# A change to a kernel

A Trainium2 kernel in Tile. Each change is traced through the code before it is run; then its result is given, and at the end why.

## The inputs

From the reference program:

~~~python
D_MODEL = 1024
BATCH = 1
SEQ = 512
DEPTH = 1
HEAD_DIM = 64
N_Q_HEADS = 8
N_KV_HEADS = 2
GQA_GROUP = N_Q_HEADS // N_KV_HEADS
D_ATTN = N_Q_HEADS * HEAD_DIM
D_KV = N_KV_HEADS * HEAD_DIM
N_CONV_GROUPS = 8
D_CONV = D_MODEL - D_ATTN
D_MIX = D_ATTN + D_CONV
D_IN = D_ATTN + 2 * D_KV + 3 * D_CONV
WINDOW = 128
BLOCK = 128
CONV_WIDTH = 3
D_FF = 2816
ROPE_THETA = 10000.0
EPS = 1e-6
N_MOD = 6
DEPTH_2 = 2
N_MIXERS = 2
CHUNK = 64
RMS_EPS = 1e-6
RWKV_HEAD = 64
RWKV_HEADS = D_MODEL // RWKV_HEAD
DECAY_LORA = max(32, int(round(1.8 * D_MODEL ** 0.5 / 32)) * 32)
A_LORA = max(32, int(round(1.8 * D_MODEL ** 0.5 / 32)) * 32)
GATE_LORA = max(32, int(round(0.6 * D_MODEL ** 0.8 / 32)) * 32)
GN_EPS = 64e-5
N_SHIFT_MIX = 6
SGU_BLOCK = 128
D_SGU = D_MODEL
SGU_GROUPS = 8
SGU_GROUP_DIM = D_SGU // SGU_GROUPS
LN_EPS = 1e-5
D_FF_2 = -(-8 * D_MODEL // (3 * 256)) * 256
N_A = (DEPTH_2 + 1) // N_MIXERS + (0 if N_MIXERS == 2 else 0)
N_B = DEPTH_2 // N_MIXERS
def setup_inputs(seed=0):
    out = dict(first_inputs(seed))
    for name, value in second_inputs(seed + 1).items():
        if name != "x":
            out[name + "_2"] = value
    return out
def setup_inputs(seed=0):
    import zlib
    import numpy as np
    out = dict(_drawn_inputs(seed))
    spreads = {}
    factors = {'attn_sinks': 3.502, 'ffn_conv_b': 6.948, 'sgu_b_in_2': 4.075, 'sgu_ln_b_2': 7.987}
    for name, (base, spread) in spreads.items():
        noise = np.random.default_rng([zlib.crc32(name.encode()), seed]).standard_normal(out[name].shape)
        drawn = base * np.exp(spread * noise) if base else spread * noise
        out[name] = __import__('jax').numpy.asarray(drawn.astype(out[name].dtype))
    for name, factor in factors.items():
        out[name] = (out[name] * factor).astype(out[name].dtype)
    return out
~~~

## The kernel

This version passes the check below. Parts that the changes do not touch are left out, as marked.

~~~python
import math
from collections import deque
from contextlib import ExitStack
import numpy as np
import concourse.bass as bass
import concourse.tile as tile
from concourse import mybir
F32 = mybir.dt.float32
F32R = mybir.dt.float32r
I32 = mybir.dt.int32
AF = mybir.ActivationFunctionType
ALU = mybir.AluOpType
AX = mybir.AxisListType
P = 128
T = 512
NB = 4
D = 1024
KD = 8
FF = 2816
RE = math.exp(-0.5)
TWO_PI = 2.0 * math.pi
def _round_bits(v, bits):
    m, e = math.frexp(v)
    return math.ldexp(round(m * (1 << bits)) / (1 << bits), e)
# ... lines 25 to 28 left out
NBIG = 16
NCH = 3
AHEAD = 1
YG = 12
MAGIC = 1.5 * 2.0**23
C_ID = 0
C_INV = 128
C_SEL = 136
C_MRW = 144
C_MAT = C_MRW + 384
C_LEV = C_MAT + 256
C_BD = C_LEV + 128
C_END = C_BD + 128
# ... lines 42 to 63 left out
ROWS = [
# ... lines 65 to 69 left out
COL = {}
NCOL = 0
# ... lines 72 to 74 left out
def build(ctx, tc, I, out):
    nc = tc.nc
    V, S, G, TE = nc.vector, nc.scalar, nc.gpsimd, nc.tensor
    cst = ctx.enter_context(tc.tile_pool(name="cst", bufs=1))
    hxp = ctx.enter_context(tc.tile_pool(name="hxp", bufs=8))
    midp = ctx.enter_context(tc.tile_pool(name="midp", bufs=1))
    padp = ctx.enter_context(tc.tile_pool(name="padp", bufs=8))
    sml = ctx.enter_context(tc.tile_pool(name="sml", bufs=6))
    reg = {}
    def open_psum(sizes):
        if "psum" in reg:
            reg["psum"].close()
        x = ExitStack()
        reg["psum"] = x
        for tag, bufs in sizes.items():
            reg[tag] = x.enter_context(tc.tile_pool(name=f"ps_{tag}", bufs=bufs, space=bass.MemoryType.PSUM, reuse_waits="tile"))
    ctx.callback(lambda: reg["psum"].close())
    open_psum({"mm": 4, "sm": 3, "pq": 1})
    def PT(tag, name, shape=None):
        return reg[tag].tile(shape or [P, T], F32, tag=tag, name=name)
    def HX(name):
        return hxp.tile([P, T], F32, tag="hx", name=name)
    def open_region(name, nbig, raw=4, hl=5, wp=True):
        x = ExitStack()
        reg["x"] = x
        reg["big"] = x.enter_context(tc.tile_pool(name=f"big{name}", bufs=nbig, reuse_waits="tile"))
        if wp:
            open_wp(name, raw, hl)
    def open_wp(name, raw=4, hl=5):
        reg["wp"] = reg["x"].enter_context(tc.tile_pool(name=f"wp{name}", bufs=hl, reuse_waits="tile"))
        reg["raw"] = raw
    ctx.callback(lambda: reg["x"].close())
    open_region("a", NBIG, raw=3)
    def open_side(name):
        if "side" in reg:
            reg.pop("side").close()
        if name:
            reg["side"] = ExitStack()
            reg["sp"] = reg["side"].enter_context(tc.tile_pool(name=name, bufs=1, side="right", reuse_waits="tile"))
    ctx.callback(lambda: open_side(None))
    open_side("sda")
    def TS(tag, bufs, name, dt=F32, shape=None):
        return reg["sp"].tile(shape or [P, T], dt, tag=tag, name=name, bufs=bufs)
    def T2(name, dt=F32, shape=None):
        return reg["big"].tile(shape or [P, T], dt, tag="t", name=name)
    def TX(tag, bufs, name, dt=F32, shape=None):
        return reg["big"].tile(shape or [P, T], dt, tag=tag, name=name, bufs=bufs)
    def PM(name, shape=None):
        return PT("mm", name, shape)
    def PS(name, shape=None):
        return PT("sm", name, shape)
    def PQ(name, shape=None):
        return PT("pq", name, shape)
    def small(name, n, bufs=None):
        return sml.tile([P, n], F32, tag=f"s{n}", name=name)
    colsf = cst.tile([P, NCOL], F32, name="cols")
    nc.sync.dma_start(out=colsf, in_=I["cols"])
    con = cst.tile([P, C_END], F32, name="con")
# ... lines 133 to 136 left out
    ones = cst.tile([P, P], F32, name="ones")
    V.memset(ones, 1.0)
    mhalf = cst.tile([P, 8], F32, name="mhalf")
    V.memset(mhalf, -0.5)
    xk = []
    for b in range(NB):
        row = []
        for c in range(2):
            t_ = HX(f"x{b}{c}")
            nc.sync.dma_start(out=t_, in_=I["x"][b * P : (b + 1) * P, c * 512 : (c + 1) * 512])
            row.append(t_)
        xk.append(row)
    cact = cst.tile([P, 8], F32, name="cact")
    S.activation(out=cact, in_=colsf[:, COL["c"] : COL["c"] + 8], func=AF.Silu)
    def col(name, i=0):
        o = COL[name] + i
        return colsf[:, o : o + 1]
    def split(src, name):
        hi = T2(name + "h", F32R)
        lo = T2(name + "l", F32R)
        S.copy(hi, src)
        V.tensor_tensor(out=lo, in0=src, in1=hi, op=ALU.subtract)
        return hi, lo
    def wchunk(W, k0, nk, c0, ncol, name, rows=P, off=0):
        raw = reg["wp"].tile([P, nk, ncol], F32, tag="raw", name=name + "r", bufs=reg["raw"])
        w = max(ncol, P)
        hi = reg["wp"].tile([P, nk, w], F32R, tag="hi", name=name + "h")
        lo = reg["wp"].tile([P, nk, w], F32R, tag="lo", name=name + "l")
        if rows == P:
            src = W[k0 * P : (k0 + nk) * P, c0 : c0 + ncol].rearrange("(k p) c -> p k c", p=P)
            nc.sync.dma_start(out=raw, in_=src)
        else:
            nc.sync.dma_start(out=raw[:rows, 0, :], in_=W[k0 : k0 + rows, c0 : c0 + ncol])
        if w > ncol:
            for z in (hi, lo):
# ... lines 172 to 175 left out
        cs = slice(off, off + ncol)
        S.copy(hi[:rows, :, cs], raw[:rows])
        V.tensor_tensor(out=lo[:rows, :, cs], in0=raw[:rows], in1=hi[:rows, :, cs], op=ALU.subtract)
        return hi, lo
    def dense(hs, W, c0, name, ncol=256, k0=0, swap=False):
        nk = len(hs)
        nm = max(1, ncol // P)
        if swap:
            pss = [PM(f"{name}p{m}", [P, 2, 256]) for m in range(2)]
        else:
            pss = [PM(f"{name}p{m}") for m in range(nm)]
        if swap:
# ... lines 188 to 210 left out
    HALF = (slice(0, 256), slice(256, 512))
    def dense_multi(specs, post, name, halves=False, pre=None):
# ... lines 213 to 231 left out
        if halves:
            for sl in HALF:
                for i in range(len(specs)):
                    for kc in range(0, nk, 4):
                        block(i, kc, sl)
        else:
            for kc in range(0, nk, 4):
                if pre:
# ... lines 240 to 242 left out
    def rpow(v, name, n=NB):
        r = small(name, n)
        G.tensor_tensor(out=r, in0=v, in1=mhalf[:, :n], op=ALU.pow)
        return r
    def mean_pow(s0, s1, d, eps, name, n=1):
        v = small(name + "v", n)
        V.tensor_tensor(out=v, in0=s0, in1=s1, op=ALU.add)
        V.tensor_scalar(out=v, in0=v, scalar1=1.0 / d, scalar2=eps, op0=ALU.mult, op1=ALU.add)
        return rpow(v, name + "r", n)
    def square_sum(src, acc):
        junk = TX("junk", 1, "junk")
        S.activation(out=junk, in_=src, func=AF.Square, accum_out=acc)
    def diag(r, name):
        t_ = sml.tile([P, P], F32, tag="diag", name=name, bufs=4)
        V.tensor_scalar(out=t_, in0=ident, scalar1=r, scalar2=None, op0=ALU.mult)
        return t_
    def to_features(src, ds, blocks, evac, name):
        w = len(blocks) * P
        sl = slice(blocks[0] * P, blocks[0] * P + w)
        for kp in range(4):
            ps = PS(f"{name}{kp}", [P, 2, 256])
            for j in range(2):
                k = 2 * kp + j
                for i, b in enumerate(blocks):
                    TE.matmul(ps[:, j, i * P : (i + 1) * P], src[b][k // 4][:, (k % 4) * P : (k % 4 + 1) * P], ds[b], start=True, stop=True)
            for j in range(2):
                evac(2 * kp + j, ps[:, j, :w], sl)
    def produce(fs, W, k0, post, name, last=False, pre=None):
        nk = len(fs)
        nw = W.shape[0] // P
        for c in range(2):
            pss = [PM(f"{name}{c}p{b}") for b in range(NB)]
            ws = {}
            for blocks in ((0,), (1,), (2,), (3,)) if last and c else (range(NB),):
                for kc in range(0, nk, 2):
                    n = min(2, nk - kc)
# ... lines 279 to 293 left out
    def bcast(r, name, w=NB):
        R = PS(name, [P, w * P])
        for b in range(w):
            TE.matmul(R[:, b * P : (b + 1) * P], r[:, b : b + 1].to_broadcast([P, P]), ident, start=True, stop=True)
        return R
    def mod_row(i, name):
        o = []
        for c in range(2):
            R = bcast(modT[:, i * 8 + c * 4 : i * 8 + c * 4 + 4], f"{name}{c}")
            t_ = TA(f"{name}row{c}")
            S.copy(t_, R)
            o.append(t_)
        return o
    def rowb(ap, name, alloc=T2):
        o = [alloc(f"{name}{q}") for q in range(2)]
        for q in range(2):
            nc.scalar.dma_start(out=o[q], in_=ap[q * 512 : (q + 1) * 512].unsqueeze(0).to_broadcast([P, 512]))
        return o
    def mmacc(acc, src, first):
        if first:
            S.activation(out=acc, in_=src, func=AF.Square)
        else:
            sq = TS("cq", 2, "sq")
            S.activation(out=sq, in_=src, func=AF.Square)
            G.tensor_tensor(out=acc, in0=acc, in1=sq, op=ALU.add)
    def rstd(acc, d, eps, name):
        ps = PS(name + "s", [P, NB])
        for b in range(NB):
            TE.matmul(ps[:, b : b + 1], acc[:, b * P : (b + 1) * P], ones[:, 0:1], start=True, stop=True)
        v = small(name + "v", NB)
        V.tensor_scalar(out=v, in0=ps, scalar1=1.0 / d, scalar2=eps, op0=ALU.mult, op1=ALU.add)
        return rpow(v, name + "r")
    modT = cst.tile([P, 48], F32, name="modT")
    ada = I["ada_w"]
    def TA(name, shape=None):
        return reg["big"].tile(shape or [P, T], F32, tag="ada", name=name, bufs=8)
    def ada_chunk(g, pe=0):
        ps = PQ(f"psada{g}", [P, 2])
        raws = []
        for kk in range(4):
            raw = TA(f"ada{g}_{kk}", [P, 2, 256])
            nc.sync.dma_start(out=raw, in_=ada[kk * 256 : (kk + 1) * 256, g * 256 : (g + 1) * 256].rearrange("(k p) c -> p k c", p=P))
            raws.append(raw)
        va = reg["big"].tile([P, 256], F32, tag="adav", name=f"adav{g}", bufs=2)
        for k in range(KD - pe):
            src, ck = raws[k // 2][:, k % 2, :], cact[:, k : k + 1]
            if k == 0:
                V.tensor_scalar(out=va, in0=src, scalar1=ck, scalar2=None, op0=ALU.mult)
            else:
                V.scalar_tensor_tensor(out=va, in0=src, scalar=ck, in1=va, op0=ALU.mult, op1=ALU.add)
        for q in range(2):
# ... lines 345 to 350 left out
    def mod(i, k):
        return modT[:, i * 8 + k : i * 8 + k + 1]
    gs1 = cst.tile([P, 8], F32, name="gs1")
    gs2 = cst.tile([P, 8], F32, name="gs2")
# ... lines 355 to 365 left out
        t_ = TS("A", 8, f"xn{k}")
        S.copy(t_, ps)
        xn.append(t_)
    def affine_split(src, s, sh, hi, lo, eng, name):
        t_ = TS(*reg["at"], name)[:, : src.shape[-1]]
        S.activation(out=hi, in_=src, func=AF.Identity, scale=s, bias=sh)
        V.tensor_scalar(out=t_, in0=src, scalar1=s, scalar2=sh, op0=ALU.mult, op1=ALU.add)
        eng.tensor_tensor(out=lo, in0=t_, in1=hi, op=ALU.subtract)
    reg["at"] = ("ptx", 2)
    hs = []
    for q in range(4):
# ... lines 377 to 380 left out
        for k in range(2 * q, 2 * q + 2):
            hi, lo = T2(f"h1_{k}h", F32R), T2(f"h1_{k}l", F32R)
            affine_split(xn[k], gs1[:, k : k + 1], mod(SH1, k), hi, lo, G if k % 2 else V, f"h1_{k}t")
            hs.append((hi, lo))
    ang, n_, t_, u_ = [TS("rope", 4, f"rope{i}") for i in range(4)]
# ... lines 386 to 417 left out
    def kvq_post(i, m, ps, sl):
        if i:
            qT[m] = rope(ps, col("b_in", m), f"q{m}")
        elif m:
            S.activation(out=vT, in_=ps, func=AF.Identity, bias=col("b_in", 5))
        else:
            kvp.append(rope(ps, col("b_in", 4), "k", 0.125))
    vT = TS("ptx", 2, "vT")
# ... lines 426 to 429 left out
        t_ = TS("kd", 3, f"kd{g}")
# ... lines 431 to 438 left out
    sinkb = cst.tile([P, 8], F32, name="sinkb")
    nc.scalar.dma_start(out=sinkb, in_=I["attn_sinks"].to_broadcast([P, 8]))
    nsink = cst.tile([P, 8], F32, name="nsink")
    V.tensor_scalar(out=nsink, in0=sinkb, scalar1=-1.0, scalar2=None, op0=ALU.mult)
    amask = con[:, C_MAT : C_MAT + 256]
    ssa = cst.tile([P, 2, NB], F32, name="ssa")
    yat = [TS("A", 8, f"yat{n}", shape=[P, 8, 64]) for n in range(NB)]
    def attn_scores(n, g):
        nk = 256 if n else 128
        mx = small(f"mx{n}{g}", 4)
        mk = amask[:, 256 - nk : 256].unsqueeze(1).to_broadcast([P, 2, nk])
# ... lines 450 to 492 left out
    def attn_start():
        if units:
            flight.append(attn_scores(*units.pop(0)))
    def attn_step():
        if flight:
            attn_pv(*flight.pop(0))
            attn_start()
    def pad_tile(name, npad):
        t_ = padp.tile([P, 516], F32, tag="pad", name=name)
        if npad:
            G.memset(t_[:, 0:npad], 0.0)
        return t_
# ... lines 505 to 508 left out
    def q_post(i, m, ps, sl):
        qT[2 + m] = rope(ps, col("b_in", 2 + m), f"q{2 + m}")
    dense_multi([(hs, w_in, 256, 0)], q_post, "q1")
    later = list(range(8, 20))
    def ada_two():
        for _ in range(2):
            if later:
                ada_chunk(later.pop(0))
    for cg in range(2):
# ... lines 518 to 521 left out
        for m in range(2):
            t_ = pad_tile(f"gb{cg}{m}", 0)[:, 0:T]
            S.activation(out=t_, in_=pss[m], func=AF.Identity, bias=col("b_in", 6 + 2 * cg + m))
            gbt.append(t_)
# ... lines 526 to 529 left out
        for m in range(2):
            j = 2 * cg + m
            pt = pad_tile(f"cp{j}", 2)
            V.scalar_tensor_tensor(out=pt[:, 2 : 2 + T], in0=pss[m], scalar=col("b_in", 14 + j), in1=gbt[m], op0=ALU.add, op1=ALU.mult)
            t_ = TS("A", 8, f"cv{j}")
# ... lines 535 to 550 left out
    def mix_norm(kc):
        if kc == 0:
            R = bcast(rstd(cacc, 512, 1e-6, "rc"), "Rc")
# ... lines 554 to 571 left out
    def two_sums(name):
        t_ = cst.tile([P, NB, 2], F32, name=name)
        return t_
# ... lines 575 to 579 left out
    def wo_post(b, c, ps):
        t_ = TS("wot", 2, "wot")
        V.tensor_tensor(out=t_, in0=ps, in1=g1row[c], op=ALU.mult)
        (V if c else G).tensor_tensor(out=xk[b][c], in0=xk[b][c], in1=t_, op=ALU.add)
        square_sum(xk[b][c], sx1[:, b, c : c + 1])
        if c == 0:
            return
        ds1[b] = diag(mean_pow(sx1[:, b, 0:1], sx1[:, b, 1:2], D, 1e-6, f"n2{b}"), f"n2d{b}")
        if b % 2:
            to_features(xk, ds1, (b - 1, b), lambda k, ps, sl: affine_split(ps, gs2[:, k : k + 1], mod(SH2, k), hs[k][0][:, sl], hs[k][1][:, sl], G if k % 2 else V, f"h2_{k}t"), f"n2t{b}")
    produce(ysp, I["w_o"], 4, wo_post, "wo", last=True, pre=lambda kc: mix_norm(kc) if kc in (0, 4) else None)
    FSPLIT = [(0, 8), (8, 16), (16, 22)]
    def ffn(hs, Wg, go, Wu, uo, Wd, act, post, name, mid=None):
        for hf, (f0, f1) in enumerate(FSPLIT):
            fs = []
            for f in range(f0, f1, 2):
                gt = []
                def ev(i, m, ps, sl):
                    if sl.stop < T:
                        return
                    if i == 0:
                        gt.append(act(ps, f + m))
                    else:
                        V.tensor_tensor(out=gt[m], in0=ps, in1=gt[m], op=ALU.mult)
                        fs.append(split(gt[m], f"{name}f{f + m}"))
                if f == 0:
                    dense_multi([(hs, Wg, go, 0), (hs, Wu, uo, 0)], ev, f"{name}a", halves=True)
                else:
                    dense_multi([(hs, Wg, go + f * P, 0)], ev, f"{name}g{f}")
                    dense_multi([(hs, Wu, uo + f * P, 0)], lambda i, m, ps, sl: ev(1, m, ps, sl), f"{name}u{f}")
# ... lines 610 to 612 left out
    def act_conv(ps, f):
        gp = pad_tile(f"gp{f}", 2)
        S.copy(gp[:, 2 : 2 + T], ps)
        t_ = TS("gt", 4, f"gt{f}")
        V.tensor_scalar(out=t_, in0=gp[:, 2 : 2 + T], scalar1=col("ffn_conv_w", 44 + f), scalar2=col("ffn_conv_b", f), op0=ALU.mult, op1=ALU.add)
        V.scalar_tensor_tensor(out=t_, in0=gp[:, 1 : 1 + T], scalar=col("ffn_conv_w", 22 + f), in1=t_, op0=ALU.mult, op1=ALU.add)
        V.scalar_tensor_tensor(out=t_, in0=gp[:, 0:T], scalar=col("ffn_conv_w", f), in1=t_, op0=ALU.mult, op1=ALU.add)
        S.activation(out=t_, in_=t_, func=AF.Silu)
        return t_
    def act_silu(ps, f):
        t_ = T2(f"gs{f}")
        S.activation(out=t_, in_=ps, func=AF.Silu)
        return t_
    ng = lambda i, j, k: col("norm_gains_2", (i * 4 + j) * 8 + k)
    xdr = nc.dram_tensor("xspill", (NB, 2, P, 512), F32).ap()
    hp_ = []
    fgg = cst.tile([P, 8], F32, name="fgg")
    V.tensor_tensor(out=fgg, in0=colsf[:, COL["final_norm_g"] : COL["final_norm_g"] + 8], in1=colsf[:, COL["norm_gains_2"] : COL["norm_gains_2"] + 8], op=ALU.mult)
    omix = cst.tile([P, 48], F32, name="omix")
    V.tensor_scalar(out=omix, in0=colsf[:, COL["rwkv_mix_2"] : COL["rwkv_mix_2"] + 48], scalar1=-1.0, scalar2=1.0, op0=ALU.mult, op1=ALU.add)
    mk = []
    fgrow = rowb(I["final_norm_g"], "fg", TA)
    sxf, sxg = two_sums("sxf"), two_sums("sxg")
    dsf = {}
    g2row = []
    def mid1(f):
        if f < 8:
            ada_chunk(20 + f // 2)
        if f == 6:
            g2row.extend(mod_row(G2, "g2"))
    def hp_evac(k, ps, sl):
        if sl.start == 0:
            hp_.append(pad_tile(f"hp{k}", 1))
            mk.append((T2(f"mk{k}h", F32R), T2(f"mk{k}l", F32R)))
        S.activation(out=hp_[k][:, 1 + sl.start : 1 + sl.stop], in_=ps, func=AF.Copy, scale=fgg[:, k : k + 1])
        mix(1, k, TS("mxt", 2, f"mkt{k}"), *mk[k], G if k % 2 else V, sl)
    def mix(c, k, t_, hi, lo, eng, sl=slice(0, T)):
        i = c * 8 + k
        S.activation(out=t_[:, sl], in_=hp_[k][:, sl], func=AF.Copy, scale=col("rwkv_mix_2", i))
        V.scalar_tensor_tensor(out=t_[:, sl], in0=hp_[k][:, 1 + sl.start : 1 + sl.stop], scalar=omix[:, i : i + 1], in1=t_[:, sl], op0=ALU.mult, op1=ALU.add)
        S.copy(hi[:, sl], t_[:, sl])
        eng.tensor_tensor(out=lo[:, sl], in0=t_[:, sl], in1=hi[:, sl], op=ALU.subtract)
    def post1(hf, b, c, ps):
        t_ = TA("wdt")
        x = xk[b][c]
        last = hf == 2 and c
        V.tensor_tensor(out=t_, in0=ps, in1=g2row[c], op=ALU.mult)
        (V if last else G).tensor_tensor(out=x, in0=x, in1=t_, op=ALU.add)
        if hf < 2:
            return
        square_sum(x, sxf[:, b, c : c + 1])
        t_ = TA("xg")
        (V if last else G).tensor_tensor(out=t_, in0=x, in1=fgrow[c], op=ALU.mult)
        square_sum(t_, sxg[:, b, c : c + 1])
        if c == 0:
            return
        rf = mean_pow(sxf[:, b, 0:1], sxf[:, b, 1:2], D, 1e-6, f"rf{b}")
        v = small("rhv", 1)
        V.tensor_tensor(out=v, in0=sxg[:, b, 0:1], in1=sxg[:, b, 1:2], op=ALU.add)
        for _ in range(2):
            V.tensor_tensor(out=v, in0=v, in1=rf, op=ALU.mult)
        V.tensor_scalar(out=v, in0=v, scalar1=1.0 / D, scalar2=1e-6, op0=ALU.mult, op1=ALU.add)
        rh = rpow(v, f"rh{b}", 1)
        V.tensor_tensor(out=rh, in0=rh, in1=rf, op=ALU.mult)
        dsf[b] = diag(rh, f"rhd{b}")
        if b % 2:
            to_features(xk, dsf, (b - 1, b), hp_evac, f"hpt{b}")
        for q in range(2):
            t_ = TS("x2", 2, f"x2{b}{q}")
            V.scalar_tensor_tensor(out=t_, in0=xk[b][q], scalar=rf, in1=fgrow[q], op0=ALU.mult, op1=ALU.mult)
            nc.scalar.dma_start(out=xdr[b, q], in_=t_)
    ffn(hs, I["w_up"], 0, I["w_up"], FF, I["w_down"], act_conv, post1, "f1", mid=mid1)
    kdr = nc.dram_tensor("kspill", (KD, P, T), F32).ap()
    rdr = nc.dram_tensor("rspill", (KD, P, T), F32).ap()
    vdr = nc.dram_tensor("vspill", (P, NB, D), F32).ap()
    gdr = nc.dram_tensor("gspill", (KD, P, T), F32).ap()
    adr = nc.dram_tensor("arspill", (KD, 2, P, 2, 2, P), F32).ap()
    bdr = nc.dram_tensor("bespill", (KD, P, NB, P), F32).ap()
    hdr = nc.dram_tensor("khspill", (KD, P, NB, P), F32).ap()
    nds = nc.dram_tensor("n2spill", (KD, 2, NB, P + 1, P), F32).ap()
    ndr = nds[:, :, :, 0:P, :]
    BS = 32
    NBK = P // BS
    NP_ = 16 * NBK
    dtt = nc.dram_tensor("dt", (2, 2, 2 * NP_, BS, BS), F32).ap()
    wr = I["rwkv_w_rkv_2"]
    nka = cst.tile([P, 8], F32, name="nka")
    V.tensor_scalar(out=nka, in0=colsf[:, COL["rwkv_k_a_2"] : COL["rwkv_k_a_2"] + 8], scalar1=-0.5, scalar2=1.0, op0=ALU.mult, op1=ALU.add)
    half = {}
    for n_ in ("rwkv_w0_2", "rwkv_a0_2", "rwkv_k_a_2"):
        half[n_] = cst.tile([P, 8], F32, name="h" + n_)
        V.tensor_scalar(out=half[n_], in0=colsf[:, COL[n_] : COL[n_] + 8], scalar1=0.5, scalar2=None, op0=ALU.mult)
    rks = cst.tile([P, 8, 2], F32, name="rks")
    for a in range(2):
        V.tensor_scalar(out=rks[:, :, a], in0=colsf[:, COL["rwkv_r_k_2"] : COL["rwkv_r_k_2"] + 8], scalar1=con[:, C_SEL + a : C_SEL + a + 1], scalar2=None, op0=ALU.mult)
    mnegs = cst.tile([P, 64], F32, name="mnegs")
    bons = cst.tile([P, 64], F32, name="bons")
    facs = cst.tile([P, 32], F32, name="facs")
    mrw = con[:, C_MRW : C_MRW + 384]
    def v4(ap):
        return ap.rearrange("p (a b) -> p a b", a=NB)
    def spill(dst, k, ps, name):
        t_ = TS("ev", 2, name)
        S.copy(t_, ps)
        nc.scalar.dma_start(out=dst[k], in_=t_)
    dense_multi([(mk, wr[1], g * 256, 0) for g in range(2)], lambda i, m, ps, sl: spill(kdr, 2 * i + m, ps, f"rk{i}{m}") if sl.stop == T else None, "rk0", halves=True)
    for g in (2, 3):
        dense_multi([(mk, wr[1], g * 256, 0)], lambda i, m, ps, sl: spill(kdr, 2 * g + m, ps, f"rk{g}{m}"), f"rk{g}")
    def mixed(c, name, engs):
        o = []
        for k in range(KD):
            hi, lo = (TS("h2", 16, f"{name}{k}{z}", F32R) if c == 3 else T2(f"{name}{k}{z}", F32R) for z in "hl")
            mix(c, k, TS("mxt", 2, f"{name}{k}t"), hi, lo, engs[k % 2])
            o.append((hi, lo))
        return o
    pl = PM("plora")
    for q, (c, W) in enumerate(((3, I["rwkv_w1_2"]), (4, I["rwkv_a1_2"]))):
        m_ = mixed(c, "mw" if q == 0 else "ma", (V, G))
        for kc in (0, 4):
            wh, wl = wchunk(W, kc, 4, 0, 64, f"lo{q}{kc}", off=64 * q)
            for k in range(4):
                hh, hl = m_[kc + k]
                f, l = q == 0 and kc + k == 0, q == 1 and kc + k == KD - 1
                TE.matmul(pl, wl[:, k, :], hh, start=f, stop=False)
                TE.matmul(pl, wh[:, k, :], hl, start=False, stop=False)
                TE.matmul(pl, wh[:, k, :], hh, start=False, stop=l)
    t_ = TS("ev", 2, "lmid")
    S.activation(out=t_[0:64], in_=pl[0:64], func=AF.Tanh)
    S.copy(t_[64:128], pl[64:128])
    midh = midp.tile([P, T], F32R, name="midh")
    midl = midp.tile([P, T], F32R, name="midl")
    S.copy(midh, t_)
    V.tensor_tensor(out=midl, in0=t_, in1=midh, op=ALU.subtract)
    open_side(None)
    reg["x"].close()
    open_psum({"mm": 3, "pw": 2, "sb": 1, "lv": 2})
    lx = ExitStack()
    ivp = lx.enter_context(tc.tile_pool(name="ivp", bufs=1, reuse_waits="tile"))
    lvp = lx.enter_context(tc.tile_pool(name="lvp", bufs=1, reuse_waits="tile"))
    T32 = [[lvp.tile([P, NB, P], F32, name=f"T32_{q}{w}") for w in range(2)] for q in range(2)]
    Xt = [lvp.tile([P, NB, P], F32, name=f"Xt{q}") for q in range(2)]
    for q in range(2):
        V.tensor_copy(Xt[q], ident.unsqueeze(1).to_broadcast([P, NB, P]))
    bdm = con[:, C_BD : C_BD + P].rearrange("p (n t) -> p n t", n=NBK).unsqueeze(1).to_broadcast([P, NB, NBK, BS])
    mx_ = ExitStack()
    mxp = mx_.enter_context(tc.tile_pool(name="mxp", bufs=1, reuse_waits="tile"))
    reg["wp"] = mx_.enter_context(tc.tile_pool(name="wpb", bufs=2, reuse_waits="tile"))
    reg["raw"] = 2
    rx = ExitStack()
    prp = rx.enter_context(tc.tile_pool(name="prp", bufs=1, side="right", reuse_waits="tile"))
    def R2(pool, tag, name, bufs=1, dt=F32, shape=None):
        return pool.tile(shape or [P, T], dt, tag=tag, name=name, bufs=bufs)
    def mixed2(c, name, engs):
        o = []
        for k in range(KD):
            hi, lo = R2(mxp, "ms", f"{name}{k}h", 18, F32R), R2(mxp, "ms", f"{name}{k}l", 18, F32R)
            mix(c, k, R2(mxp, "mx", f"{name}{k}t", 2), hi, lo, engs[k % 2])
            o.append((hi, lo))
        return o
    lor = {}
    def lora_w(q):
        raw = HX(f"lwr{q}")
        hi, lo = R2(prp, "lwh", f"lwh{q}", dt=F32R), R2(prp, "lwl", f"lwl{q}", dt=F32R)
        nc.sync.dma_start(out=raw[0:64], in_=I["rwkv_w2_2"][:, q * 512 : (q + 1) * 512])
        nc.sync.dma_start(out=raw[64:128], in_=I["rwkv_a2_2"][:, q * 512 : (q + 1) * 512])
        S.copy(hi, raw)
        V.tensor_tensor(out=lo, in0=raw, in1=hi, op=ALU.subtract)
        lor["w"] = (hi, lo)
    def prep(j):
        if j % 4 == 0:
            lora_w(j // 4)
        wh, wl = lor["w"]
        tmp = lambda nm: R2(prp, "pt", f"{nm}{j}", 9)
        pad5 = lambda nm: R2(prp, "pp", f"{nm}{j}", 5, shape=[P, NB, 129])
        kj, rj = tmp("kj"), tmp("rj")
        nc.sync.dma_start(out=kj, in_=kdr[j])
        nc.sync.dma_start(out=rj, in_=rdr[j])
        js = slice((j % 4) * P, (j % 4 + 1) * P)
        def lora(rows, name):
            p_ = PT("pw", name)
            TE.matmul(p_, wl[rows, js], midh[rows], start=True, stop=False)
            TE.matmul(p_, wh[rows, js], midl[rows], start=False, stop=False)
            TE.matmul(p_, wh[rows, js], midh[rows], start=False, stop=True)
            return p_
        sg = pad5("sg")
        G.memset(sg[:, :, 0:1], 0.0)
        pw = lora(slice(0, 64), f"pw{j}")
        S.activation(out=sg[:, :, 1:], in_=v4(pw), func=AF.Tanh, scale=0.5, bias=half["rwkv_w0_2"][:, j : j + 1])
        at = tmp("at")
        pa = lora(slice(64, 128), f"pa{j}")
        S.activation(out=at, in_=pa, func=AF.Tanh, scale=0.5, bias=half["rwkv_a0_2"][:, j : j + 1])
        kk = tmp("kk")
        V.tensor_scalar(out=kk, in0=kj, scalar1=col("rwkv_k_k_2", j), scalar2=None, op0=ALU.mult)
        sq = tmp("sq")
        S.activation(out=sq, in_=kk, func=AF.Square)
        for ch in range(NB):
            V.tensor_tensor_scan(out=sg[:, ch, :], data0=ones[:, 0:1].to_broadcast([P, 129]), data1=sg[:, ch, :], initial=0.0, op0=ALU.add, op1=ALU.add)
        yield
        dd = pad5("dd")
        V.tensor_tensor(out=dd, in0=sg, in1=sg[:, :, 64:65].to_broadcast([P, NB, 129]), op=ALU.subtract)
        e1 = pad5("e1")
        e2 = pad5("e2")
        S.activation(out=e1, in_=dd, func=AF.Exp, scale=-0.5 * RE)
        S.activation(out=e2, in_=dd, func=AF.Exp, scale=0.5 * RE)
        k2 = tmp("k2")
        V.tensor_scalar(out=k2, in0=at, scalar1=half["rwkv_k_a_2"][:, j : j + 1], scalar2=nka[:, j : j + 1], op0=ALU.mult, op1=ALU.add)
        V.tensor_tensor(out=k2, in0=k2, in1=kj, op=ALU.mult)
        V.scalar_tensor_tensor(out=at, in0=at, scalar=1.0, in1=kk, op0=ALU.add, op1=ALU.mult)
        rk = tmp("rk")
        G.tensor_tensor(out=rk, in0=rj, in1=k2, op=ALU.mult)
        ps = PT("pw", f"psn{j}", [P, 2, NB, 2])
        for ch in range(NB):
            cs = slice(ch * P, (ch + 1) * P)
            TE.matmul(ps[:, 0, ch, :], sq[:, cs], con[:, C_SEL : C_SEL + 2], start=True, stop=True)
            TE.matmul(ps[:, 1, ch, :], rk[:, cs], rks[:, j, :], start=True, stop=True)
        mneg = mnegs[:, 8 * j : 8 * j + 8]
        V.tensor_scalar(out=mneg, in0=ps[:, 0].rearrange("p a b -> p (a b)"), scalar1=1e-24, scalar2=-2.0, op0=ALU.max, op1=ALU.mult)
        V.tensor_copy(bons[:, 8 * j : 8 * j + 8], ps[:, 1].rearrange("p a b -> p (a b)"))
        V.reciprocal(mneg, mneg)
        yield
        arl = [R2(prp, "ar", f"ar{j}{hf}", 4, shape=[P, 2, 2, P]) for hf in range(2)]
        be = R2(prp, "be", f"be{j}", 2, shape=[P, NB, P])
        kh = R2(prp, "kh", f"kh{j}", 2, shape=[P, NB, P])
        for hf in range(2):
            hs_ = slice(2 * hf, 2 * hf + 2)
            V.tensor_tensor(out=arl[hf][:, :, 0, :], in0=v4(kk)[:, hs_, :], in1=e1[:, hs_, 0:P], op=ALU.mult)
        V.tensor_tensor(out=be, in0=v4(at), in1=e2[:, :, 1:], op=ALU.mult)
        nc.sync.dma_start(out=bdr[j], in_=be)
        for a in range(2):
            sl = slice(64 * a, 64 * a + 64)
            ps = PT("sb", f"sb{j}{a}", [P, NB, P])
            for ch in range(NB):
                TE.matmul(ps[:, ch, :], be[sl, ch, :], arl[ch // 2][sl, ch % 2, 0, :], start=True, stop=True)
            q = R2(prp, "n2t", f"n2t{j}{a}", 2, shape=[P, NB, P])
            if a:
                V.tensor_tensor(out=q, in0=ps, in1=mneg[:, a::2].unsqueeze(2).to_broadcast([P, NB, P]), op=ALU.mult)
            else:
                for ch in range(NB):
                    S.activation(out=q[:, ch, :], in_=ps[:, ch, :], func=AF.Copy, scale=mneg[:, 2 * ch : 2 * ch + 1])
            nc.sync.dma_start(out=ndr[j, a].rearrange("c s t -> s c t"), in_=q)
            yield
        for hf in range(2):
            hs_ = slice(2 * hf, 2 * hf + 2)
            V.tensor_tensor(out=arl[hf][:, :, 1, :], in0=v4(rj)[:, hs_, :], in1=e1[:, hs_, 1:], op=ALU.mult)
            nc.sync.dma_start(out=adr[j, hf], in_=arl[hf])
        V.tensor_tensor(out=kh, in0=v4(k2), in1=e2[:, :, 1:], op=ALU.mult)
        nc.sync.dma_start(out=hdr[j], in_=kh)
        V.tensor_tensor(out=facs[:, 4 * j : 4 * j + 3], in0=e1[:, 0:3, P], in1=e2[:, 1:4, 0], op=ALU.mult)
        yield
    def inv_blocks(p):
        g = R2(ivp, "ig", f"g{p}", shape=[P, BS, BS])
        rows = nds.rearrange("j a c s t -> (j a c s t)")[p * 32 * (P + 1) * P : (p + 1) * 32 * (P + 1) * P]
        rows = rows.rearrange("(q x) -> q x", q=P)[:, 0 : BS * P].rearrange("q (s t) -> q s t", t=P)
        nc.sync.dma_start(out=g, in_=rows[:, :, 0:BS])
        tmp = R2(ivp, "it", f"tmp{p}", shape=[P, BS, BS])
        yield
        for j in range(1, BS - 1):
            m = BS - 1 - j
            nij = g[:, j, j + 1 :].unsqueeze(1).to_broadcast([P, j, m])
            tj = g[:, 0:j, j : j + 1].to_broadcast([P, j, m])
            G.tensor_tensor(out=tmp[:, 0:j, 0:m], in0=nij, in1=tj, op=ALU.mult)
            G.tensor_tensor(out=g[:, 0:j, j + 1 :], in0=g[:, 0:j, j + 1 :], in1=tmp[:, 0:j, 0:m], op=ALU.add)
            if j % 4 == 3:
                yield
        G.affine_select(out=g, in_=g, pattern=[[-1, BS], [1, BS]], compare_op=ALU.is_gt, fill=0.0, base=0, channel_multiplier=0)
        G.memset(g.rearrange("p a b -> p (a b)")[:, :: BS + 1], 1.0)
        V.tensor_copy(tmp, g.rearrange("p a b -> p b a"))
        for w, t_ in enumerate((tmp, g)):
            nc.sync.dma_start(out=dtt[p, w], in_=t_)
        yield
    Tinv = [[None, None] for _ in range(KD)]
    def lev(b, which=(0, 2)):
        lm = con[:, C_LEV : C_LEV + P].bitcast(I32).unsqueeze(1).to_broadcast([P, NB, P])
        lo, hi = slice(0, 64), slice(64, 128)
        def unit(q):
            j, a = 2 * b + q // 2, q % 2
            n2t = R2(lvp, "n2", f"n2{j}{a}", 2, shape=[P, NB, P])
            nc.sync.dma_start(out=n2t, in_=ndr[j, a].rearrange("c s t -> s c t"))
            Tm, Tt = T32[a]
            for w in range(2):
                dc = R2(lvp, "dc", f"dc{b}{q}{w}", 3, shape=[P, NB, BS])
                nc.sync.dma_start(out=dc, in_=dtt[b // 2, w].rearrange("(u n) s t -> (n s) u t", n=NBK)[:, 16 * (b % 2) + 4 * q : 16 * (b % 2) + 4 * q + 4])
                G.tensor_tensor(out=T32[a][w].rearrange("p c (n t) -> p c n t", n=NBK), in0=dc.unsqueeze(2).to_broadcast([P, NB, NBK, BS]), in1=bdm, op=ALU.mult)
            X = Xt[a]
            yield
            px = PT("lv", f"px{b}{q}", [P, NB, P])
            for ch in range(NB):
                TE.matmul(px[:, ch, :], n2t[:, ch, :], Tm[:, ch, :], start=True, stop=True)
            V.copy_predicated(out=X, mask=lm, data=px)
            yield
            pt = PT("lv", f"pt{b}{q}", [P, NB, P])
            for ch in range(NB):
                TE.matmul(pt[:, ch, :], X[:, ch, :], Tt[:, ch, :], start=True, stop=True)
            Tq = R2(lvp, "Tq", f"Tq{b}{q}", 8, shape=[P, NB, P])
            S.copy(Tq, pt)
            pp = PT("lv", f"pp{b}{q}", [P, 2, NB, 64])
            for ch in range(NB):
                TE.matmul(pp[lo, 0, ch, :], Tt[lo, ch, lo], X[lo, ch, lo], start=True, stop=True)
            T1 = lvp.tile([64, NB, 64], F32, tag="t1", name=f"T1{b}{q}")
            S.copy(T1, pp[lo, 0])
            yield
            for ch in range(NB):
                TE.matmul(pp[hi, 0, ch, :], n2t[lo, ch, hi], T1[:, ch, :], start=True, stop=True)
            X1 = lvp.tile([P, NB, 64], F32, tag="x1", name=f"X1{b}{q}")
            V.tensor_copy(X1[hi], pp[hi, 0])
            yield
            for ch in range(NB):
                TE.matmul(pp[lo, 1, ch, :], X1[hi, ch, :], Tq[hi, ch, hi], start=True, stop=True)
            S.copy(Tq[lo, :, hi], pp[lo, 1])
            Tinv[j][a] = Tq
            yield
        for q0 in which:
            gs = [unit(q0), unit(q0 + 1)]
            while gs:
                for g in list(gs):
                    if next(g, gs) is gs:
                        gs.remove(g)
                yield
    def run(*gens):
        gens = list(gens)
        while gens:
            for g in list(gens):
                if next(g, gens) is gens:
                    gens.remove(g)
    def ev(name, shape=None):
        return HX(name)
    def evd(dst, ps, name):
        t_ = ev(name)
        S.copy(t_, ps)
        nc.scalar.dma_start(out=dst, in_=t_)
    m_ = mixed2(0, "mr", (V, G))
    pss = dense(m_, wr[0], 0, "rr0")
    for m in range(2):
        evd(rdr[m], pss[m], f"rr0{m}")
    def dense_rest():
        for g in range(1, 4):
            pss = dense(m_, wr[0], g * 256, f"rr{g}")
            for m in range(2):
                evd(rdr[2 * g + m], pss[m], f"rr{g}{m}")
            yield
        mg_ = mixed2(5, "mg", (V, G))
        yield
        gm = []
        for i_, (c0, nc_) in enumerate(((0, 128), (128, 32))):
            p_ = dense(mg_, I["rwkv_g1_2"], c0, f"lg{i_}", ncol=nc_)[0]
            t_ = ev(f"tg{i_}")
            S.activation(out=t_, in_=p_, func=AF.Tanh, scale=0.5)
            V.tensor_scalar(out=t_, in0=t_, scalar1=0.5, scalar2=0.5, op0=ALU.mult, op1=ALU.add)
            hi, lo = R2(mxp, "ms", f"gm{i_}h", 18, F32R), R2(mxp, "ms", f"gm{i_}l", 18, F32R)
            S.copy(hi, t_)
            V.tensor_tensor(out=lo, in0=t_, in1=hi, op=ALU.subtract)
            gm.append((hi, lo))
            yield
        for q in range(2):
            ws = [wchunk(I["rwkv_g2_2"], 0, 1, q * 512, 512, f"ga{q}"), wchunk(I["rwkv_g2_2"], 128, 1, q * 512, 512, f"gb{q}", rows=32)]
            for m in range(4):
                ms = slice(m * P, (m + 1) * P)
                pg = PM(f"pg{q}{m}")
                for i_, rows in enumerate((128, 32)):
                    (wh, wl), (hh, hl) = ws[i_], gm[i_]
                    TE.matmul(pg, wl[:rows, 0, ms], hh[:rows], start=i_ == 0, stop=False)
                    TE.matmul(pg, wh[:rows, 0, ms], hl[:rows], start=False, stop=False)
                    TE.matmul(pg, wh[:rows, 0, ms], hh[:rows], start=False, stop=i_ == 1)
                evd(gdr[4 * q + m], pg, f"pg{q}{m}")
            yield
        mv_ = mixed2(2, "mv", (V, G))
        for g in range(4):
            pss = dense(mv_, wr[2], g * 256, f"rv{g}", swap=True)
            for q in range(2):
                t_ = ev(f"v{g}{q}", [P, 2, 256])
                S.copy(t_, pss[q])
                nc.scalar.dma_start(out=vdr[:, 2 * q : 2 * q + 2, g * 256 : (g + 1) * 256], in_=t_)
            yield
    def preps(j0):
        for j in range(j0, KD):
            yield from prep(j)
    def prep_seq():
        for j in range(4):
            yield from prep(j)
        yield from inv_blocks(0)
        for j in range(4, 6):
            yield from prep(j)
        rest = [lev(0), preps(6)]
        while rest:
            for g in list(rest):
                if next(g, rest) is rest:
                    rest.remove(g)
            yield
        yield from inv_blocks(1)
    run(dense_rest(), prep_seq())
    mx_.close()
    open_psum({"sa": 2, "z0": 1, "z1": 1, "z2": 1, "lv": 2, "wo": 1})
    rwp = lx.enter_context(tc.tile_pool(name="rwp", bufs=2, reuse_waits="tile"))
    rx.close()
    rx = ExitStack()
    ygp = rx.enter_context(tc.tile_pool(name="ygp", bufs=YG, side="right", reuse_waits="tile"))
    reg["wp"] = rx.enter_context(tc.tile_pool(name="wpo", bufs=2, side="right", reuse_waits="tile"))
    reg["raw"] = 2
    rwq = rx.enter_context(tc.tile_pool(name="rwq", bufs=1, side="right", reuse_waits="tile"))
    St = [rwp.tile([P, P], F32, name=f"St{q}", bufs=1) for q in range(6)]
    for q in range(6):
        G.memset(St[q], 0.0)
    yg = {}
    def chain(j):
        c = j % 3
        sa = lambda name, shape=None: PT("sa", name, shape)
        arl = [R2(rwp, "ar", f"car{j}{hf}", 6, shape=[P, 2, 2, P]) for hf in range(2)]
        be = R2(rwp, "be", f"cbe{j}", 3, shape=[P, NB, P])
        kh = R2(rwp, "kh", f"ckh{j}", 3, shape=[P, NB, P])
        vt = pad_tile(f"vt{j}", 0)[:, 0:T].rearrange("p (a b) -> p a b", a=NB)
        gw = R2(rwq, "gw", f"gw{j}", 2, shape=[P, P])
        gt = pad_tile(f"gt{j}", 0)[:, 0:T]
        for hf in range(2):
            nc.sync.dma_start(out=arl[hf], in_=adr[j, hf])
            if hf == 0:
                nc.sync.dma_start(out=be, in_=bdr[j])
                nc.sync.dma_start(out=kh, in_=hdr[j])
                nc.sync.dma_start(out=vt, in_=vdr[:, :, j * P : (j + 1) * P])
        nc.sync.dma_start(out=gw, in_=I["rwkv_gn_w_2"][:, j * P : (j + 1) * P].to_broadcast([P, P]))
        nc.sync.dma_start(out=gt, in_=gdr[j])
        mneg, fac, bon = mnegs[:, 8 * j : 8 * j + 8], facs[:, 4 * j : 4 * j + 4], bons[:, 8 * j : 8 * j + 8]
        Y = R2(rwq, "Y", f"Y{j}", 3, shape=[P, NB, P])
        Sprev = None
        def score_a(ch):
            AK = []
            for a in range(2):
                sl = slice(64 * a, 64 * a + 64)
                ar = arl[ch // 2][sl, ch % 2]
                ps = sa(f"sa{j}{ch}{a}")
                TE.matmul(ps[:, 0:256], kh[sl, ch, :], ar.rearrange("p a b -> p (a b)"), start=True, stop=True)
                TE.matmul(ps[:, 256:384], be[sl, ch, :], ar[:, 1, :], start=True, stop=True)
                ak = R2(rwp, f"ak{c}", f"ak{j}{ch}{a}", 4, shape=[P, 384])
                V.tensor_tensor(out=ak, in0=ps[:, 0:384], in1=mrw, op=ALU.mult)
                AK.append(ak)
            p2 = sa(f"tk{j}{ch}", [P, 2, P])
            TE.transpose(p2[:, 0, :], be[:, ch, :], ident)
            TE.transpose(p2[:, 1, :], kh[:, ch, :], ident)
            tk = R2(rwp, f"tk{c}", f"tk{j}{ch}", 2, shape=[P, 4, P])
            S.copy(tk[:, 0:2, :], p2)
            return AK, tk
        nxt = score_a(0)
        yield
        for ch in range(NB):
            AK, tk = nxt
            ar = arl[ch // 2][:, ch % 2]
            vj = vt[:, ch, :]
            z, U = tk[:, 2, :], tk[:, 3, :]
            zb = PT(f"z{c}", f"zb{j}{ch}", [P, 3, P])
            pz, pu, pq = zb[:, 0, :], zb[:, 1, :], zb[:, 2, :]
            if ch:
                TE.matmul(pz, ar[:, 0, :], Sprev, start=True, stop=False)
            for a in range(2):
                vs = slice(64 * a, 64 * a + 64)
                TE.matmul(pz[:, vs], AK[a][:, 0:P], vj[:, vs], start=not ch, stop=not ch or a == 1)
            S.copy(z, pz)
            yield
            for a in range(2):
                vs = slice(64 * a, 64 * a + 64)
                TE.matmul(pu[:, vs], Tinv[j][a][:, ch, :], z[:, vs], start=True, stop=True)
            for a in range(2):
                vs = slice(64 * a, 64 * a + 64)
                V.tensor_scalar(out=U[:, vs], in0=pu[:, vs], scalar1=mneg[:, 2 * ch + a : 2 * ch + a + 1], scalar2=None, op0=ALU.mult)
            if ch < NB - 1:
                nxt = score_a(ch + 1)
            yield
            if ch < NB - 1:
# ... lines 1079 to 1081 left out
                for a in range(2):
                    sl = slice(64 * a, 64 * a + 64)
                    f_ = fac[sl, ch : ch + 1]
                    if ch == 0:
                        V.tensor_scalar(out=Sn[sl, sl], in0=pq[sl, sl], scalar1=f_, scalar2=None, op0=ALU.mult)
                    else:
                        S.activation(out=Sn[sl, sl], in_=Sprev[sl, sl], func=AF.Copy, scale=f_)
                        V.scalar_tensor_tensor(out=Sn[sl, sl], in0=pq[sl, sl], scalar=f_, in1=Sn[sl, sl], op0=ALU.mult, op1=ALU.add)
# ... lines 1090 to 1092 left out
            for a in range(2):
                vs = slice(64 * a, 64 * a + 64)
                TE.matmul(py[:, vs], AK[a][:, P : 2 * P], vj[:, vs], start=not ch, stop=False)
                TE.matmul(py[:, vs], AK[a][:, 2 * P : 3 * P], U[:, vs], start=False, stop=not ch or a == 1)
            S.copy(Y[:, ch, :], py)
            if ch < NB - 1:
# ... lines 1099 to 1103 left out
        st6 = sml.tile([P, 8, 6], F32, tag="gst", name=f"gst{j}", bufs=2)
        mv = sml.tile([P, 8, 2], F32, tag="gmv", name=f"gmv{j}", bufs=2)
# ... lines 1106 to 1127 left out
        hi, lo = ygp.tile([P, T], F32R, tag="yg", name=f"yg{j}h"), ygp.tile([P, T], F32R, tag="yg", name=f"yg{j}l")
# ... lines 1129 to 1131 left out
        yield
    hacc = [[HX(f"ha{b}{c}") for c in range(2)] for b in range(NB)]
    def wo(b, put, tag="wo"):
        ws = [wchunk(I["rwkv_w_o_2"], 2 * b, 2, c * 512, 512, f"wo{b}{c}") for c in range(2)]
# ... lines 1136 to 1146 left out
    def add_h(blk, c, ps, first, last):
        if first:
            S.copy(hacc[blk][c], ps)
        else:
            V.tensor_tensor(out=hacc[blk][c], in0=ps, in1=hacc[blk][c], op=ALU.add)
    levs, act = deque((j, lev(j // 2, (2 * (j % 2),))) for j in range(2, KD)), {}
    nlev, nxt = 2, 0
    while act or nxt < KD:
        while len(act) < NCH and nxt < nlev:
            act[nxt] = chain(nxt)
# ... lines 1157 to 1163 left out
    for b in range(3):
        run(wo(b, add_h))
    rorow = rowb(I["norm_gains_2"][0, 1], "rog", lambda name: pad_tile(name, 0)[:, 0:T])
    lx.close()
    open_region("c", 46, wp=False)
# ... lines 1169 to 1176 left out
    class Resid:
        def __init__(self, i, nj, nxt, name, hh=None, row=None):
            self.nxt, self.name = nxt, name
            self.hh = hh or [[HX(f"{name}h{b}{c}") for c in range(2)] for b in range(NB)]
            self.row = row or rowb(I["norm_gains_2"][i, nj], name + "g")
            self.sh, self.sx = two_sums(name + "sh"), two_sums(name + "sx")
            self.ds = {}
            if nxt:
                self.hs = [(T2(f"{name}n{k}h", F32R), T2(f"{name}n{k}l", F32R)) for k in range(KD)]
        def put(self, b, c, ps, first=True, last=True):
# ... lines 1187 to 1190 left out
            if first:
                src = ps
            else:
                V.tensor_tensor(out=h, in0=ps, in1=h, op=ALU.add)
                src = h
            if last:
                square_sum(src, self.sh[:, b, c : c + 1])
                (V if c or first else G).tensor_tensor(out=h, in0=src, in1=self.row[c], op=ALU.mult)
                if c:
                    self.finish(b)
        def evac(self, k, ps, sl):
            hi, lo = self.hs[k]
            g_ = ng(*self.nxt, k)
            S.activation(out=hi[:, sl], in_=ps, func=AF.Copy, scale=g_)
            V.scalar_tensor_tensor(out=lo[:, sl], in0=ps, scalar=g_, in1=hi[:, sl], op0=ALU.mult, op1=ALU.subtract)
        def finish(self, b):
            r = mean_pow(self.sh[:, b, 0:1], self.sh[:, b, 1:2], D, 1e-6, f"{self.name}r{b}")
            for c in range(2):
                x = xk[b][c]
                V.scalar_tensor_tensor(out=x, in0=self.hh[b][c], scalar=r, in1=x, op0=ALU.mult, op1=ALU.add)
                if self.nxt:
                    square_sum(x, self.sx[:, b, c : c + 1])
                else:
                    nc.sync.dma_start(out=out[b * P : (b + 1) * P, c * 512 : (c + 1) * 512], in_=x)
            if self.nxt:
# ... lines 1216 to 1218 left out
    def ffn_block(hs, i, name, nxt):
        res = Resid(i, 3, nxt, name)
        ffn(hs, I["ffn_w_gate_2"][i], 0, I["ffn_w_up_2"][i], 0, I["ffn_w_down_2"][i], act_silu,
            lambda hf, b, c, ps: res.put(b, c, ps, hf == 0, hf == 2), name)
        return res.hs if nxt else None
    res = Resid(0, 1, (0, 2), "ro", hacc, rorow)
    open_psum({"mm": 4, "sm": 4})
# ... lines 1226 to 1264 left out
    for b in range(NB):
        st6 = sml.tile([P, 2, 6], F32, tag="st6", name=f"st{b}")
# ... lines 1267 to 1289 left out
        t_ = T2(f"sgt{g}", shape=[P, NB, P])
# ... lines 1291 to 1297 left out
_INS = [
# ... lines 1299 to 1303 left out
_KEEP = {"positions", "attn_sinks", "rwkv_gn_w_2"}
# ... lines 1305 to 1317 left out
def kernel(**inputs):
    import concourse.bacc as _bacc
    from concourse.bass_utils import run_bass_kernel_spmd as _run
    arrays = host_arrays(inputs)
    nc = _bacc.Bacc("TRN2", target_bir_lowering=False, num_devices=1)
    aps = {n: nc.dram_tensor(f"in_{n}", a.shape, mybir.dt.from_np(a.dtype), kind="ExternalInput").ap() for n, a in arrays.items()}
    out = nc.dram_tensor("out_0", (T, D), F32, kind="ExternalOutput").ap()
    with tile.TileContext(nc, schedule_with_timeline_sim=True) as tc:
        with ExitStack() as ctx:
            build(ctx, tc, aps, out)
    r = _run(nc, [{f"in_{n}": a for n, a in arrays.items()}], core_ids=[0])
    return r.results[0]["out_0"].reshape(1, T, D)
~~~

## The check

Each version is built for the chip and then run in the instruction-level simulator with its race detector on. The run must end, and the outputs must be finite and agree with the reference within bounds. A version can fail by a data race, a semaphore race, a deadlock, NaN or inf, wrong values, a read of memory that it has not written, or a refusal by the build. The simulator fills memory that was never written with NaN and refuses most reads of bytes that still belong to an earlier tile. Tile gives a tile its slot at its first write; tiles of one tag take their slots in the order in which the code first writes them, while other ready work may be reordered; a deadlock over slots is found when the kernel is built.

## Change 1, to the kernel above

~~~diff
--- before.py
+++ after.py
@@ -771,7 +771,7 @@
         return o
     lor = {}
     def lora_w(q):
-        raw = HX(f"lwr{q}")
+        raw = pad_tile(f"lwr{q}", 0)[:, 0:T]
         hi, lo = R2(prp, "lwh", f"lwh{q}", dt=F32R), R2(prp, "lwl", f"lwl{q}", dt=F32R)
         nc.sync.dma_start(out=raw[0:64], in_=I["rwkv_w2_2"][:, q * 512 : (q + 1) * 512])
         nc.sync.dma_start(out=raw[64:128], in_=I["rwkv_a2_2"][:, q * 512 : (q + 1) * 512])
@@ -935,7 +935,7 @@
                 if next(g, gens) is gens:
                     gens.remove(g)
     def ev(name, shape=None):
-        return HX(name)
+        return hxp.tile(shape or [P, T], F32, tag="hx", name=name)
     def evd(dst, ps, name):
         t_ = ev(name)
         S.copy(t_, ps)
~~~

### Trace

1. Hunk 1: `lora_w`'s `raw` leaves pool `hxp` (tag "hx", 8 slots, [P,512]) for pool `padp` (tag "pad", 8 slots, [P,516]), sliced `[:, 0:T]`. Two tiles are affected, `lwr0` and `lwr1`. Hunk 2: `ev` keeps tag "hx" but honours `shape`. Only `ev(f"v{g}{q}", [P, 2, 256])` passes one, so 8 tiles become [P,2,256]; the others stay [P,512].

2. Bytes in hunk 2: 2*256*4 = 2048 per partition, equal to 512*4, so the "hx" slot size is unchanged. `S.copy(t_, pss[q])` now has [P,2,256] on both sides, since `dense` with `swap` makes `PM(..., [P, 2, 256])`. The store target `vdr[:, 2 * q : 2 * q + 2, g * 256 : (g + 1) * 256]` is [P,2,256] as well. The flattened order is the same as before. The body of `dense` is partly left out, but its printed allocation settles the shape.

3. Operands in hunk 1: `pad_tile(name, 0)` skips the memset. Two DMAs fill `raw[0:64]` and `raw[64:128]`, columns 0..511, from 64-row sources. `S.copy(hi, raw)` and the subtraction read exactly these 128 x 512 elements. Columns 512..515 are never read. The row pitch is 2064 bytes, start addresses stay 4-byte aligned, and partitions come from dim 0. No unwritten byte is read.

4. Who owns the 8 pad slots when `lwr0` is first written? `hp_evac` appends `pad_tile(f"hp{k}", 1)` for k = 0..7, exactly 8 tiles. They are read by `mix` in "mw", "ma", "mr", then "mg" and "mv". The last two lie inside `dense_rest`, which interleaves with `prep_seq`. So `lwr0` is a ninth pad tile while all eight are live.

5. Trace order: `run` takes `dense_rest` first. Trip 1 records g=1, then `prep(0)` calls `lora_w(0)`. Trips 2 and 3 record g=2 and g=3; trip 4 records the "mg" mixes, trips 5 and 6 the two `gm` parts, trips 7 and 8 the gate outputs, and trip 9 begins with the "mv" mixes. Thus `lwr0` must wait for a reader recorded about eight trips later. Can it overwrite `hp_[0]` early? The slot release depends on all accessors, including `mv0`, so the write waits and `hp_` stays intact.

6. Does that wait close a cycle? A cycle needs some instruction up to `mv0` to depend on `lwr0`. `dense_rest` takes slots from "ms", "mx", "wpb", PSUM "mm", and "hx". `prep` takes "lwh", "lwl", "pt", "pp", "ar", "be", "kh", "n2t", in `lora_w` also "pad", and PSUM "pw" and "sb". After the change "hx" is no longer shared during this phase. No tag is common to the two.

7. Data edges: `prep` reads `rdr[j]`, written by `evd(rdr[...])`; this points from dense to prep. `dense_rest` writes `rdr`, `gdr` and `vdr`, and reads weights, `hp_` and `omix`; none comes from `prep`. `prep` writes `bdr`, `ndr`, `adr`, `hdr`, `mnegs`, `bons` and `facs`, none of which `dense_rest` reads.

8. "ms" progress: 18 slots, "mr" holds 16. "mg" gets slots as the g=3 matmuls finish, "mv" as the gate matmuls finish. The two `gm` pairs bring 16+4 = 20 requests, with "mg" tiles released after the `lg` products. None needs `prep`.

9. Could queue order supply the missing edge, with the sync DMA of `lwr0` standing before the weight loads of g=2? The instruction without a slot is not ready, and other ready work may be reordered ahead of it. Weight DMAs, dense matmuls and mixes therefore proceed; `mv0..mv7` release `hp_`, then `lwr0` gets a slot. `prep` starts late, which costs time only.

10. `lwr1`: `prep(4)` comes after 20 prep yields and the 9 of `inv_blocks(0)`, beyond the 12 of `dense_rest`. Pad slots are free by then. "lwh" has one slot, and its `lwh0` readers are `prep(0..3)`, all earlier. `chain`'s `vt` and `gt` follow in pad order, after `lwr1`; `chain` is partly left out, but its printed pad requests come after `run(...)`.

11. Removed "hx" use: `lwr` no longer takes "hx" turns among `evd` tiles. Each `evd` tile still has an ACT write and a DMA read before release, and generated waits cover these.

12. Forecast: the riskiest access is the DMA into `lwr0` while eight `hp_` tiles are live. It is closed by steps 6 and 9: no "mg" or "mv" instruction depends on `prep`, so the release is reachable. The remaining risk is a scheduler that cannot pass the blocked write, which would be a deadlock at build. A pass is more likely.

Verdict before the run: it passes the check (chance of passing: 66 in 100).

### Result

The version passed the check.

## Why change 1 passed

A near version deadlocked:

~~~text
DeadlockException: Deadlock detected!
Tile lwh1_7372 (needed by I-7376, InstTensorCopy from kernel.py::778) is waiting for a slot of tag 'lwh' of pool 'prp' (bufs=1); all of that tag's slots are held by lwh0_6057.
Tile mg3t_6290 (needed by I-6291, InstActivation from kernel.py::651) is waiting for a slot of tag 'mx' of pool 'mxp' (bufs=2); all of that tag's slots are held by mg1t_6276, mg2t_6283.
Tile rr00_5982 (needed by I-5983, InstTensorCopy from kernel.py::942) is waiting for a slot of tag 'pad' of pool 'padp' (bufs=8); all of that tag's slots are held by hp0_4976, hp1_4986, hp2_5001, hp3_5011, hp4_5026, hp5_5036, hp6_5051, hp7_5061.
[cut]
~~~

From that version to this one:

~~~diff
--- before.py
+++ after.py
@@ -772,5 +772,5 @@
     lor = {}
     def lora_w(q):
-        raw = HX(f"lwr{q}")
+        raw = pad_tile(f"lwr{q}", 0)[:, 0:T]
         hi, lo = R2(prp, "lwh", f"lwh{q}", dt=F32R), R2(prp, "lwl", f"lwl{q}", dt=F32R)
         nc.sync.dma_start(out=raw[0:64], in_=I["rwkv_w2_2"][:, q * 512 : (q + 1) * 512])
@@ -936,6 +936,5 @@
                     gens.remove(g)
     def ev(name, shape=None):
-        t_ = pad_tile(name, 0)[:, 0:T]
-        return t_.rearrange("p (a b) -> p a b", a=shape[1]) if shape else t_
+        return hxp.tile(shape or [P, T], F32, tag="hx", name=name)
     def evd(dst, ps, name):
         t_ = ev(name)
~~~

The weakest place is the evacuation of the `rr` products: all eight "pad" slots hold `hp_`, whose last readers are the "mv" mixes. `ev` now takes `tag="hx"`, with 8 slots. Its earlier holders, `xk`, have their last printed reads before this phase, in `to_features` and in the `x2` products stored to `xdr`. So `evd` drains PSUM "mm", the `rr` products finish, the 16 "ms" tiles of "mr" are freed, "mg" and "mv" run, and `hp_` is released. Only then does `lwr0` get its pad slot, and nothing in `dense_rest` needs `prep`.

The near version wrote `rr00` through `pad_tile` in `ev`. Its message names `rr00` waiting on "pad", held by hp0 to hp7. Without that copy the three "mm" banks cannot turn over, the "mr" pairs stay live for g=1 to 3, and "mg" finds 2 of 18 "ms" slots free. The message shows "mx" held by mg1t and mg2t, likely because mg1's `hi` has no slot. Then `hp_` never ends. `lwh0` is held likely because `prep` waits for `rdr`. The rule is in the code and the message: a tile whose write must precede a slot's last reader cannot wait for that slot.

On a chip. No chip run of this version is shown, and a pass in the simulator leaves that open.

The trace in hindsight. The forecast was right. Steps 4 to 7 decided it: `lwr0` waits for `hp_`, and no tag or data edge leads from `prep` back to `dense_rest`. The counts hold: 8 shaped `ev` tiles, 12 yields of `dense_rest`, 20 of four `prep` calls, 9 of `inv_blocks(0)`. The gap is in step 11, which covers "hx" release among `evd` tiles but never asks whether the eight `xk` tiles, also "hx", are still live. Steps 2, 6 and 8 lean on `dense`, partly left out. The pass settles the scheduler doubt of steps 9 and 12: the blocked `lwr0` write did not stop the rest.

To carry over. When a change moves temporaries to another pool tag, list who holds that tag's slots at that moment, and check whether releasing them depends on the new tile's own write or on anything downstream of it.
